# A change to a kernel

A Trainium2 kernel in raw Bass. Each change is traced through the code before it is run; then its result is given, and at the end why.

## The inputs

From the reference program:

~~~python
D_MODEL = 1024
BATCH = 1
SEQ = 256
DEPTH = 2
CHUNK = 64
Q_BLOCK = 128
LN_EPS = 1e-5
SB_HEADS = 8
SB_HEAD_DIM = 64
SB_WIDTH = SB_HEADS * SB_HEAD_DIM
RET_HEADS = 4
RET_HEAD_DIM = 128
RET_WIDTH = RET_HEADS * RET_HEAD_DIM
EVEN_IN = 3 * SB_WIDTH + 4 * RET_WIDTH
EVEN_MIX = SB_WIDTH + RET_WIDTH
DIFF_HEADS = 8
DIFF_HEAD_DIM = 64
DIFF_V_DIM = 2 * DIFF_HEAD_DIM
DIFF_QK = DIFF_HEADS * 2 * DIFF_HEAD_DIM
DIFF_VW = DIFF_HEADS * DIFF_V_DIM
ODD_IN = 2 * DIFF_QK + DIFF_VW
N_GROUPS = 4
EXPERTS_PER_GROUP = 8
N_EXPERTS = N_GROUPS * EXPERTS_PER_GROUP
TOP_K = 2
EXPERT_FF = 512
MOE_BLOCK = 128
N_EVEN = (DEPTH + 1) // 2
N_ODD = DEPTH // 2
GRID_W = 64
CTX_LEN = 256
N_MIXERS = 4
EPS = 1e-6
ROPE_THETA = 10000.0
NEG_INF = -1e30
HEAD_DIM = 64
D_FF = -(-(8 * D_MODEL) // (3 * 256)) * 256
SWA_HEADS = D_MODEL // HEAD_DIM
SWA_KV_HEADS = 4
SWA_WINDOW = 128
NA_HEADS = D_MODEL // HEAD_DIM
NA_KH = 8
NA_KW = 16
NA_QCB = 16
NA_SLAB = 2 * NA_KW
MLA_HEADS = 16
MLA_NOPE = 64
def setup_inputs(seed=0):
    out = dict(first_inputs(seed))
    for name, value in second_inputs(seed + 1).items():
        if name != "x":
            out[name + "_2"] = value
    return out
def setup_inputs(seed=0):
    import zlib
    import numpy as np
    out = dict(_drawn_inputs(seed))
    spreads = {}
    factors = {'b_ada': 2.813,
     'ret_gn_g': 8.0,
     'lambda_q1': 3.441,
     'lambda_k1': 5.108,
     'lambda_q2': 3.379,
     'lambda_k2': 4.735,
     'diff_subln_g': 8.0,
     'moe_b_group': 8.0,
     'moe_b_router': 5.877,
     'b_ada_2': 4.385,
     'g_mix_2': 8.0,
     'g_ffn_2': 2.67,
     'swa_g_q_2': 8.0,
     'swa_g_k_2': 8.0,
     'swa_sink_2': 8.0,
     'na_g_q_2': 8.0,
     'na_g_k_2': 8.0,
     'na_rpb_2': 8.0}
    for name, (base, spread) in spreads.items():
        noise = np.random.default_rng([zlib.crc32(name.encode()), seed]).standard_normal(out[name].shape)
        drawn = base * np.exp(spread * noise) if base else spread * noise
        out[name] = __import__('jax').numpy.asarray(drawn.astype(out[name].dtype))
    for name, factor in factors.items():
        out[name] = (out[name] * factor).astype(out[name].dtype)
    return out
~~~

## The kernel

This version passes the check below. Parts that the changes do not touch are left out, as marked.

~~~python
from contextlib import ExitStack
import numpy as np
import concourse.bass as bass
from concourse import mybir
F32 = mybir.dt.float32
I32 = mybir.dt.int32
ALU = mybir.AluOpType
ACT = mybir.ActivationFunctionType
AX_X = mybir.AxisListType.X
P = 128
D = 1024
KT = D // P
S = 256
# ... lines 14 to 28 left out
RING = 12
SPARE = 4
# ... lines 31 to 33 left out
GRP = 4
# ... lines 35 to 68 left out
X_BANKS, CTX_BANKS, ALL_BANKS = (0, 1, 2, 3, 4), (5, 6, 7), tuple(range(8))
CHUNKS = -(-FFT // 4)
U_DVE = 6
# ... lines 72 to 100 left out
def shape_constants():
# ... lines 102 to 155 left out
    half = 16
# ... lines 157 to 166 left out
def build(nc, a, out):
    ctx = ExitStack()
    with ctx:
        def sb(name, shape, dt=F32):
            return ctx.enter_context(nc.sbuf_tensor(name, shape, dt))
        def sem(name):
            return ctx.enter_context(nc.semaphore(name))
# ... lines 174 to 180 left out
        mod = sb("mod", [P, 4, 48, 2])
# ... lines 182 to 191 left out
        bank = [ctx.enter_context(nc.psum_tensor(f"bank{i}", [P, 512], F32)) for i in range(8)]
# ... lines 193 to 198 left out
        first = res[:, 1].rearrange("p k s -> p (k s)")
        decay = first[:, 0:1536].rearrange("p (h w) -> p h w", w=384)
        after = first[:, 1920:2048]
# ... lines 202 to 306 left out
        tile0, slot0 = {}, {}
        loads = []
        state = {"t": 0, "x": ALL_BANKS, "at": 0, "ctx": 0}
# ... lines 310 to 314 left out
        bank_of, nth, ahead = [], [], []
# ... lines 316 to 325 left out
        def x_banks(banks):
            state["x"], state["at"] = banks, 0
        def new_load(src, rel):
            r = order.pop(0)
            order.append(r)
            per_pos[r] += 1
            loads.append((r, per_pos[r], src, rel, last_on[r]))
            made_at.append(state["t"] - 0.5)
            last_on[r] = len(loads) - 1
# ... lines 335 to 349 left out
        def place_by_release(first, given_up):
# ... lines 351 to 361 left out
            def usable(n):
                early, late = n < phase_at[1, 0, 0], n >= given_up
# ... lines 364 to 374 left out
        def job(name, tiles, sources=(), release=None):
            tile0[name] = state["t"]
            slot0[name] = len(loads)
            for _ in range(tiles):
                new_tile(state["x"][state["at"] % len(state["x"])])
                state["at"] += 1
            for i, src in enumerate(sources):
                by_tile = release is None or i == len(sources) - 1
                new_load(src, ("tile", state["t"] - 1) if by_tile else ("down", release + i + 1))
        def panel(w, g):
            return [w[g, half].rearrange("p (k n) -> p k n", n=512) for half in range(2)]
        ada_nth = {}
        def ada_jobs(L, g0, g1):
            w = a["w_ada"][L] if L < 2 else a["w_ada_2"][L - 2]
            for g in range(g0, g1):
                ada_nth[L, g] = len(ada_nth)
                job(f"ada{L}.{g}", 1, panel(w, g))
        dot_at, dot_nth, down_at = {}, {}, {}
        def dot_jobs(L, s0, s1):
            w = a["w_ada_t"][L] if L < 2 else a["w_ada_2_t"]
            for i in range(s0, s1):
                dot_nth[L, i] = len(dot_nth) + 1
                dot_at[L, i] = len(loads)
                new_load(w[i if L < 2 else i - 8].rearrange("p (k n) -> p k n", n=D), ("dots", dot_nth[L, i]))
# ... lines 399 to 429 left out
        def ctx_ahead(blocks):
            for kind, i in todo:
                key, src = context_sources(kind, i)
# ... lines 433 to 441 left out
        def ctx_jobs(*point):
            n = ctx_plan(*point)
            points[point], todo[:n] = todo[:n], []
            for kind, i in points[point]:
                if kind == "head":
                    if i < HQ:
                        ctx_tile("S", i)
# ... lines 449 to 451 left out
                        ctx_tile("T", i - 3)
                elif kind != "sq":
                    ctx_tile(kind, i)
                key, src = context_sources(kind, i)
# ... lines 456 to 485 left out
        def winograd_jobs(name, g, sources):
            x0, y0, z0 = (0, 1, 2) if g % 2 == 0 else (3, 4, 5)
            tile0[name] = state["t"]
            slot0[name] = len(loads)
            for b in (x0, x0, x0, x0, y0, z0, z0):
                new_tile(b)
            for src in sources:
                new_load(src, ("tile", state["t"] - 1))
        def down_jobs(L):
            v = a["w_down_2"]
            tile0[f"down{L}"] = state["t"]
            for b in (6, 4, 5, 1, 7, 3, 2, 0):
                new_tile(b)
            for i in range(FFT // 2):
                down_at[L, i] = len(loads)
                new_load(v[L - 2, i].rearrange("p (k n) -> p k n", n=D), ("down", (L - 2) * TAIL + i + 1) if i < TAIL
# ... lines 502 to 521 stand in the diff
        job("sbS1", 4)
        job("even.4", 4, panel(a["even_w_in"][0], 4))
        dot_jobs(0, 20, 22)
        ada_jobs(2, 2, 3)
        job("sbR1", 4)
        job("even.5", 2, panel(a["even_w_in"][0], 5))
        dot_jobs(0, 22, 24)
        ada_jobs(2, 3, 4)
        job("sbO1", 2)
        job("retS", 4)
        job("even.6", 4, panel(a["even_w_in"][0], 6))
        job("adafin2a", 1)
        job("retO", 4)
        ada_jobs(2, 4, 6)
# ... lines 536 to 554 left out
        for part in "cef":
# ... lines 556 to 595 left out
        for part in "cef":
# ... lines 597 to 606 left out
        for L in (2, 3):
            w_in = a["swa_w_qkv_2"][0] if L == 2 else a["na_w_qkv_2"][0]
# ... lines 609 to 647 left out
            for g in range(2):
                job(f"out{L}.{g}", 4, panel(w_o, g))
            job(f"rms{L}b", 1)
            job(f"fill{L}b", 1)
            for g in range(GU_PANELS):
                winograd_jobs(f"gu{L}.{g}", g, panel(a["w_gate_up_2"][L - 2], g))
                if L == 2 and g < 10:
                    dot_jobs(3, 8 + g, 9 + g)
            down_jobs(L)
        place_by_release(ahead_at, phase_at[1, 4, "g"])
        assert all(loads[n][3][0] in ("phase", "context") for e in ends for _, n in e) and GRP == 4 and MAX_GROUPS <= 8
        SEQ = [(2 * (n // 2) + d, n % 2) for n in range(HQ) for d in range(2)]
        SB0 = {2: DIFF_HEADS, 3: DIFF_HEADS + len(SEQ)}
        NB = {2: 0, 3: 10}
        RMS_N = {2: (5, 6), 3: (7, 8)}
        U_N = {2: (26, 34), 3: (42, 50)}
# ... lines 664 to 670 stand in the diff
                return tile2["nrm", i]
            if i < 12:
                return tile0[f"in3.{1 + i // 4}"] + 2 * (i % 4) + 1
            return tile0["in3.4"] + (1, 2, 4, 5)[i % 4]
        def IT(g, i):
            if g < 5:
                return tile0[f"in3.{g}"] + (i if g < 1 else 2 * i if g < 4 else 3 * i)
            return tile0["in3.last" if i else "in3.5"]
# ... lines 679 to 682 left out
        def PT(name, product):
            return tile0[name] + W_TILES.index(product)
# ... lines 685 to 691 left out
        filled = [sem(f"bank{i}_filled") for i in range(8)]
        moved = [sem(f"bank{i}_moved") for i in range(8)]
        loaded = [sem(f"slot{i}_loaded") for i in range(RING + SPARE)]
# ... lines 695 to 703 left out
        dots_done = sem("modulation_dots_ready")
# ... lines 705 to 741 left out
        root_nth = {}
        LOGS, SILU, LOG, ROOT = "natural_log_exp_and_others", "silu_and_others", "natural_log", "sqrt_and_others"
# ... lines 744 to 750 stand in the diff
        c_z, c_e, c_p = sem("ctx_maxima"), sem("ctx_exponentials"), sem("ctx_probabilities")
        def is_filled(eng, t):
            eng.wait_ge(filled[bank_of[t]], nth[t])
        def is_moved(eng, t):
            eng.wait_ge(moved[bank_of[t]], nth[t])
        def T(name, i=0):
            return tile0[name] + i
        def B(t):
            return bank[bank_of[t]]
        block = ctx.enter_context(nc.Block())
        @block.sync
        def _(sp):
            def expert_load(l, e, ph, r, landed):
                at = slice(e, e + 1) if isinstance(e, int) else bass.ds(e - 1, 1)
                if ph < 4:
                    w = a["moe_w1"] if ph < 2 else a["moe_w3"]
                    src = w[l, at, ph % 2].rearrange("a p (k n) -> p (a k) n", n=512)
                else:
                    src = a["moe_w2"][l, at, ph - 4].rearrange("a p (k n) -> p (a k) n", n=D)
                dst = places[r].rearrange("p (k n) -> p k n", n=src.shape[2])
                sp.dma_start(dst, src).then_inc(landed, 16)
            def expert_id(at):
                return sp.value_load(info[0:1, at], min_val=1, max_val=N_EXPERTS)
            def left_over(l):
# ... lines 775 to 777 left out
                with sp.Fori(0, more) as i:
                    e = [expert_id(bass.ds(1 + RANKED + GRP * i + j, 1)) for j in range(GRP)]
                    for ph in range(6):
                        n, m0 = 6 * PASSES[l], RING + len(IN_LOOP[l])
                        if ph < 3:
                            twice = [GRP * ph + j for j in range(GRP) if GRP * ph + j < 2 * RING - m0]
                            freed, first = n + (max(twice) + m0) // GRP - 5, 1
                            for j in range(GRP):
# ... lines 786 to 788 left out
                                else:
                                    first = max(first, v)
                            if first < freed:
                                sp.wait_ge(m["phase"], 6 * i + first + (freed - first) * ((i + 7) >> 3))
                            else:
                                sp.wait_ge(m["phase"], 6 * i + first)
# ... lines 795 to 808 left out
            for n, (r, count, src, _, before) in enumerate(loads):
# ... lines 810 to 815 left out
                elif before is not None:
# ... lines 817 to 822 left out
                    elif kind == "dots":
                        sp.wait_ge(dots_done, v)
                    elif kind == "phase":
                        sp.wait_ge(moe[loads[before][2][0]]["phase"], v)
# ... lines 827 to 837 left out
                else:
                    dst = places[r].rearrange("p (k n) -> p k n", n=src.shape[2])
                    sp.dma_start(dst, src).then_inc(loaded[r], 16)
# ... lines 841 to 848 left out
        def _(pe):
            def open_tile(t):
                if ahead[t] is not None:
                    is_moved(pe, ahead[t])
                return B(t)
            def mm(o, l, r, start=True, stop=True):
                return pe.matmul(o, l, r, start=start, stop=stop, skip_group_check=True)
            def slot(n):
                r, count, src = loads[n][0:3]
                pe.wait_ge(loaded[r], 16 * count)
                return places[r].rearrange("p (k n) -> p k n", n=src.shape[2])
            def panel_slots(name):
                n = slot0[name]
                s0, s1 = slot(n), slot(n + 1)
                return lambda k: (s0, s1)[k // 4][:, k % 4]
            def ada(L, g0, g1):
                pe.wait_ge(condrep_done, 1)
                for g in range(g0, g1):
                    t = T(f"ada{L}.{g}")
                    b = open_tile(t)
                    w = panel_slots(f"ada{L}.{g}")
                    for k in range(KT):
                        j = k % 4
                        r = mm(b[32 * j:32 * j + 32, :], condrep[:, k, :], w(k), start=k < 4, stop=k >= 4)
                    r.then_inc(filled[bank_of[t]], 1)
# ... lines 874 to 880 stand in the diff
                    r = mm(b[:, 0:2 * (a1 - a0)], const[:, lo + 96 - 32 * q:lo + 224 - 32 * q],
                           adac[:, q, a0:a1].rearrange("p a c -> p (a c)"), start=q == 0, stop=q == 3)
                r.then_inc(filled[bank_of[t]], 1)
            def project(name, rhs, width, tiles=4, first_tile=0, w=None):
                w = w or panel_slots(name)
                for i in range(tiles):
                    t = T(name, first_tile + i)
                    b = open_tile(t)
                    for k in range(KT):
                        r = mm(b[:, 0:width], w(k)[:, P * i:P * i + P], rhs(k), start=k == 0, stop=k == KT - 1)
                    r.then_inc(filled[bank_of[t]], 1)
            def project_tokens(name, streams, c0, c1, first_tile=0, w=None):
                w = w or panel_slots(name)
                i = 0
                for s in range(streams):
                    for tb in range(2):
# ... lines 897 to 902 left out
                        r.then_inc(filled[bank_of[t]], 1)
            def one_tile(t, calls):
# ... lines 905 to 907 left out
                r.then_inc(filled[bank_of[t]], 1)
            def norm_sums(name):
# ... lines 910 to 921 left out
                r.then_inc(filled[bank_of[t]], 1)
# ... lines 923 to 931 left out
                r.then_inc(filled[bank_of[v]], 1)
                if name == "ln0b":
                    keep_clock("fill0b", 11)
            def keep_clock(name, n):
# ... lines 936 to 939 left out
                mm(b[:, 0:P], ones, ident).then_inc(filled[bank_of[t]], 1)
                mm(b[:, 0:P], ones, ident).then_inc(moved[bank_of[t]], 1)
            def modulated(n):
                seen = set()
                def rhs(k):
                    if k not in seen:
                        if n:
                            pe.wait_ge(u_act, KT * n - U_DVE + k + 1)
                        elif k < U_DVE:
                            pe.wait_ge(u_dve, k + 1)
                        else:
                            pe.wait_ge(u_act, k - U_DVE + 1)
                        seen.add(k)
                    return u[:, 0, k]
# ... lines 954 to 973 left out
            def ctx(*point):
                for kind, i in points[point]:
                    if kind == "rms":
# ... lines 977 to 980 left out
                        r.then_inc(filled[bank_of[ctile[kind, i]]], 1)
# ... lines 982 to 995 left out
                    elif kind == "head":
# ... lines 997 to 1005 left out
                            one_tile(ctile["S", i], lambda o: [
                                (o[:, S * b:S * b + S], cq[at, i // 2, P * b:P * b + P], keys) for b in range(2)])
                        if i % 2 and i >= 5:
                            pair = (i - 5) // 2
                            is_moved(pe, ctile["T", 2 * pair])
                            is_moved(pe, ctile["T", 2 * pair + 1])
# ... lines 1012 to 1015 left out
                        if 3 <= i < HQ + 3:
                            v = i - 3
                            pe.wait_ge(c_p, v + 1)
                            t = ctile["T", v]
# ... lines 1020 to 1024 left out
                            r.then_inc(filled[bank_of[t]], 1)
# ... lines 1026 to 1057 left out
            def square_sums(t, n_sq, width, squares):
                b = open_tile(t)
                for k in range(KT):
                    pe.wait_ge(sq_act, KT * (n_sq - 1) + k + 1)
                    r = mm(b[:, 0:width], ones, squares(k), k == 0, k == KT - 1)
# ... lines 1063 to 1072 stand in the diff
                        is_moved(pe, T("even.0", h // 2))
                        is_moved(pe, T("even.1", h // 2))
                        one_tile(T(f"sbS{b}", i), lambda o: [
# ... lines 1076 to 1085 left out
                def sb_values(b):
# ... lines 1087 to 1089 left out
                    for i in range(2):
# ... lines 1091 to 1093 left out
                        for tb, (lo, hi) in enumerate(((0, 256), (128, 256))):
                            for j in range(2):
                                h = 4 * b + 2 * i + j
                                src = sb_l[:, 2 * i + j, 0:256] if tb == 0 else sb_l[:, 2 * i + j, 256:384]
# ... lines 1098 to 1105 stand in the diff
                sb_sums(0)
                project("even.3", rhs, S)
                ada(2, 1, 2)
                sb_values(0)
                sb_scores(1)
                project("even.4", rhs, S)
                ada(2, 2, 3)
                sb_sums(1)
                project_tokens("even.5", 1, 0, 512)
                ada(2, 3, 4)
# ... lines 1116 to 1155 left out
            def odd():
                def scores(n):
                    maps = [open_tile(T(f"dS{n}", m)) for m in range(2)]
                    for lo, hi in ((0, 128), (128, 384)):
                        for m in range(2):
# ... lines 1161 to 1163 left out
                            if lo:
                                r.then_inc(filled[bank_of[T(f"dS{n}", m)]], 1)
# ... lines 1166 to 1182 left out
                for n in range(3, DIFF_HEADS + 4):
# ... lines 1184 to 1187 left out
                    if 3 <= n < DIFF_HEADS + 3:
# ... lines 1189 to 1192 left out
                        for c in range(3):
                            src = (0, 128, 256)[c]
                            r = pe.transpose(o[:, src:src + P], da[:, h % 2, src:src + P], ident)
                        r.then_inc(filled[bank_of[t]], 1)
# ... lines 1197 to 1228 left out
            def routing(l):
# ... lines 1230 to 1239 left out
                r.then_inc(filled[bank_of[t]], 1)
                if l == 0:
                    ada(1, 2, 4)
                def tokens_first(n0, n1):
                    for i in range(n0, n1):
# ... lines 1245 to 1249 left out
                        r.then_inc(filled[bank_of[t]], 1)
# ... lines 1251 to 1268 left out
            def spread_rows(l):
                pe.wait_ge(route_dve, 2 * l + 2)
                for i in range(2):
# ... lines 1272 to 1277 left out
                    r.then_inc(filled[bank_of[t]], 1)
            passes = {}
            def experts(l):
# ... lines 1281 to 1333 left out
                for i, ranks in enumerate(PASS_RANKS[l]):
                    experts = len(ranks)
                    def ranked(ph, j):
                        r, count = loads[phase_at[l, i, ph] + j][0:2]
                        pe.wait_ge(loaded[r], 16 * count)
# ... lines 1339 to 1357 left out
            def rms_sums(name, n_sq):
# ... lines 1359 to 1376 left out
                r.then_inc(filled[bank_of[t]], 1)
                keep_clock(1).then_inc(filled[bank_of[idle]], 1)
# ... lines 1379 to 1381 left out
                def rhs(k):
                    if k not in seen:
                        pe.wait_ge(u_act, base + k + 1)
                        seen.add(k)
                    return u[:, 0, k]
# ... lines 1387 to 1391 left out
            def rotate(i):
                pe.wait_ge(nrm_q, at2(i) + 1)
                src = wq[:, i] if i < 8 else kx[:, i - 8]
                one_tile(RT(i), lambda o: [(o[:, 0:S], K("rot"), src)])
            def scores(L, n):
                if L == 2:
                    pe.wait_ge(nrm_done, 3 + n // 2)
                tiles = [T(f"aS{L}.{n}", d) for d in range(2)]
                for t in tiles:
                    open_tile(t)
                for far in range(2):
                    for d in range(2):
# ... lines 1404 to 1413 left out
                        if far:
                            r.then_inc(filled[bank_of[tiles[d]]], 1)
# ... lines 1416 to 1423 left out
            def attention(L):
                for n in range(2, HQ + 5):
# ... lines 1426 to 1446 left out
                    if 2 <= n < HQ + 2:
                        v = n - 2
                        for d in range(2):
# ... lines 1450 to 1455 left out
                            r.then_inc(filled[bank_of[t]], 1)
                for pair in range(HQ // 2):
                    is_moved(pe, T(f"aO{L}.{pair}"))
            def ffn(L):
# ... lines 1460 to 1465 left out
                def product(g, name, w, rhs):
# ... lines 1467 to 1472 left out
                    r.then_inc(filled[bank_of[t]], 1)
                def half(g, i):
                    s = slot(slot0[f"gu{L}.{g}"] + i)
                    return lambda k, c: s[:, k, 2 * P * c:2 * P * c + 2 * P]
                def early(g):
# ... lines 1478 to 1503 left out
                def part(name, i, lhs, rhs, tiles=4):
# ... lines 1505 to 1531 left out
                for i in range(TAIL):
# ... lines 1533 to 1545 left out
                    part("p4b", i, w[:, 1, 768:1024], e[:, 2], 2).then_inc(down_used, 1)
                ends = [operands(i) for i in range(TAIL, FFT // 2)]
                def last(name, lhs, rhs, tiles=4):
# ... lines 1549 to 1552 left out
                    r.then_inc(filled[bank_of[t]], 1)
# ... lines 1554 to 1565 left out
            def second(L):
# ... lines 1567 to 1599 left out
                else:
# ... lines 1601 to 1609 left out
                    for i in range(2):
                        t = IT(4, i)
                        o = open_tile(t)
                        for part in range(2):
                            for k in range(4 * part, 4 * part + 4):
                                r = mm(o[:, :], u[:, 0, k, P * i:P * i + P], w(k), k == 0, k == KT - 1)
                            if part:
                                r.then_inc(filled[bank_of[t]], 1)
# ... lines 1618 to 1648 left out
        def _(act):
# ... lines 1650 to 1687 left out
            def modulate(L, half):
                act.wait_ge(mod_done, MOD_N[L, half])
                for k in range(U_DVE, KT):
                    f(u[:, 0, k], x[:, k], ACT.Identity, scale=mod[:, L, 24 * half + 8 + k, 0:1],
                      bias=mod[:, L, 24 * half + k, 0:1]).then_inc(u_act, 1)
                cnt["u"] += U_DVE
            def modulate_norm(name, L, half):
                n = NORM[name]
                which, at = NORM_AHEAD[L, half]
                act.wait_ge(mod_done, MOD_N[L, half])
                for k in range(KT):
                    act.wait_ge(norm_done, KT * (n - 1) + k + 1)
                    f(u[:, 0, k], x[:, k], ACT.Identity, scale=mod[:, L, 24 * half + 8 + k, 0:1],
                      bias=mod[:, L, 24 * half + k, 0:1]).then_inc(u_act, 1)
                for k in range(KT):
                    act.wait_ge(u_act, KT * n - U_DVE + k + 1)
# ... lines 1704 to 1711 left out
            def ctx(*point):
                for kind, i in points[point]:
# ... lines 1714 to 1722 left out
                    elif kind == "rms":
                        L, half = divmod(4 + i, 2)
                        inverse_root(ctile[kind, i], crow, S, D, "eps_rms")
                        act.wait_ge(mod_done, MOD_N[L, half])
                        for k in range(KT):
                            act.wait_ge(c_cent, KT * i + k + 1)
                            f(uc[:, k], uc[:, k], ACT.Identity, bias=mod[:, L, 24 * half + k, 1:2]).then_inc(c_u, 1)
# ... lines 1730 to 1757 left out
                            t = ctile["S", i]
                            if i >= 4:
                                is_filled(act, ctile["T", i - 4])
# ... lines 1761 to 1771 left out
                            copy_tile(ctile["T", v], cpT[:, v % 2].rearrange("p a s -> p (a s)"), 512)
# ... lines 1773 to 1800 left out
            def even():
                modulate(0, 0)
                act.dma_start(first, a["first"]).then_inc(first_in, 16)
# ... lines 1804 to 1917 left out
            def rms(L, half, name):
# ... lines 1919 to 1932 left out
                act.wait_ge(mod_done, MOD_N[L, half])
                for k in range(KT):
                    cnt["cent"] += 1
                    act.wait_ge(cent_done, cnt["cent"])
                    f(u[:, 0, k], u[:, 0, k], ACT.Identity, bias=mod[:, L, 24 * half + k, 0:1]).then_inc(u_act, 1)
            def head_norms(L):
                def square(i):
                    j = at2(i) if L == 2 else i
                    if L == 3 and i < 8:
                        src = nq[:, i]
                        is_moved(act, IT(i // 4, i % 4))
                    elif L == 3:
                        src = nk[:, i - 8]
                        is_moved(act, IT(i // 4, i % 4))
                    else:
                        src = wq[:, i] if i < 8 else kx[:, i - 8]
# ... lines 1949 to 1951 left out
                    f(nsq(j), src, ACT.Square).then_inc(nsq_done, 1)
# ... lines 1953 to 2045 left out
            act.dma_start(cols[:, :], a["cols"]).then_inc(cols_in, 16)
            act.dma_start(const[:, 0:2 * P], a["const"][:, 0:2 * P]).then_inc(ident_in, 16)
            table(SILU)
# ... lines 2049 to 2060 stand in the diff
            experts(1)
            second(2)
            second(3)
        @block.vector
        def _(dve):
            cnt = {"chain": 0, "cent": 0, "sums": 0, "squares": 0}
            def step(ins):
                cnt["chain"] += 1
                ins.then_inc(chain_v, 1)
                dve.wait_ge(chain_v, cnt["chain"])
            tt, ts, stt = dve.tensor_tensor, dve.tensor_scalar, dve.scalar_tensor_tensor
            def ada(L, g0, g1):
                for g in range(g0, g1):
                    t = T(f"ada{L}.{g}")
                    if ada_nth[L, g]:
                        dve.wait_ge(chain_adac, ada_nth[L, g])
                    is_filled(dve, t)
                    dve.transpose(adaT[:, :], B(t)[:, :]).then_inc(moved[bank_of[t]], 1)
                    is_moved(dve, t)
                    v = adaT[:, :].rearrange("p (a q r) -> p q a r", a=4, q=4)
                    for c in range(2):
                        r = dve.tensor_copy(adac[:, :, 4 * g:4 * g + 4, c], v[:, :, :, 8 * c + (8 if L >= 2 else 0)])
# ... lines 2083 to 2089 stand in the diff
                   ALU.add).then_inc(moved[bank_of[t]], 1)
                is_moved(dve, t)
                if L:
                    scales(L, part)
# ... lines 2094 to 2100 left out
            def dots(L, s0, s1):
                n = {0: 0, 1: 0 if s0 < 8 else 1, 3: 2}[L]
                for i in range(s0, s1):
                    r, count = loads[dot_at[L, i]][0:2]
                    dve.wait_ge(loaded[r], 16 * count)
                    for c in range(2):
                        w = places[r][:, D * c:D * c + D]
                        v = dve.tensor_tensor_reduce(out=w, in0=w, in1=spread_in[n], scale=1.0,
                                                     scalar=C("b_ada", 48 * L + 2 * i + c, 1), op0=ALU.mult, op1=ALU.add,
                                                     accum_out=mod[:, L, 2 * i + c, 0:1])
                    v.then_inc(dots_done, 1)
            def dots_ready(L, part):
                dve.wait_ge(dots_done, dot_nth[L, 7 if part == "a" else 23])
                scales(L, part)
            def fold(scale, shift, which, at):
# ... lines 2116 to 2119 left out
                ts(g, g, ALPHA, None, ALU.mult)
                return ts(b, b, ALPHA, None, ALU.mult)
            def scales(L, part):
                if L < 2 and part == "b":
                    ts(mod[:, L, 16:24, 0], mod[:, L, 16:24, 0], 1.0, None, ALU.add)
# ... lines 2125 to 2131 stand in the diff
                else:
                    g = C(name, KT * (L - 2), KT).unsqueeze(2).broadcast_to([P, KT, 2])
                    w = 1 if (L, part) == (3, "b") else 2
# ... lines 2135 to 2142 stand in the diff
                dve.tensor_copy(o, B(t)[:, 0:width]).then_inc(moved[bank_of[t]], 1)
            def ctx(*point):
                for kind, i in points[point]:
                    if kind == "rms":
                        L, half = divmod(4 + i, 2)
                        root_ready(ctile[kind, i])
                        for k in range(KT):
                            stt(uc[:, k], hc[:, k], mod[:, L, 24 * half + 8 + k, 1:2], crow, ALU.mult,
# ... lines 2151 to 2156 left out
                    elif kind == "head":
# ... lines 2158 to 2170 left out
                        if i < HQ:
                            t = ctile["S", i]
# ... lines 2173 to 2176 left out
                            ts(sm[:, 4:6], sm[:, 0:2], C("sink", i, 1), -1.0, ALU.max, ALU.mult).then_inc(c_z, 1)
# ... lines 2178 to 2200 left out
            def token_norm(name):
                t, v, n = T(name), T(name, 1), NORM[name]
                def centre(k0, k1):
                    v = x[:, k0:k1]
                    tt(v, v, mrow.unsqueeze(1).broadcast_to([P, k1 - k0, S]), ALU.subtract).then_inc(centred, k1 - k0)
# ... lines 2206 to 2209 left out
                ts(mrow, B(t)[:, 0:S], 1.0 / D, None, ALU.mult).then_inc(moved[bank_of[t]], 1)
# ... lines 2211 to 2216 left out
                ts(vrow, vrow, 0.0, None, ALU.max).then_inc(var_done, 1)
# ... lines 2218 to 2236 left out
            def add_mixer(L):
# ... lines 2238 to 2241 left out
                for g in range(2):
# ... lines 2243 to 2253 left out
                    if L == 0 and g == 0:
                        ada_sums(2, "b")
            def even():
# ... lines 2257 to 2260 left out
                dve.wait_ge(ident_in, 16)
                spread(0, 0)
                dve.tensor_copy(condrep[:, :, 0:8], cond[:, 0:8].unsqueeze(2).broadcast_to([P, KT, 8]))
# ... lines 2264 to 2281 stand in the diff
                    for i in range(4):
                        t = T(f"sbS{b}", i)
                        is_filled(dve, t)
# ... lines 2285 to 2287 left out
                    step(ts(sb_t, sb_z, 0.0, None, ALU.max))
# ... lines 2289 to 2292 left out
                def sb_exponents(b):
                    for i in range(4):
                        t = T(f"sbR{b}", i)
                        is_filled(dve, t)
                        tt(sb_z[:, i], sb_z[:, i], B(t)[:, 0:384], ALU.subtract).then_inc(moved[bank_of[t]], 1)
# ... lines 2298 to 2314 stand in the diff
                for i in range(4):
                    copy_tile(T("even.3", i), rq[:, i], S)
                ada(2, 1, 2)
                sb_distances(1)
                dots(0, 20, 21)
                sb_softplus(1)
                dots(0, 21, 22)
                ada(2, 2, 3)
                sb_exponents(1)
                dots(0, 22, 24)
                dots_ready(0, "b")
                ada(2, 3, 4)
# ... lines 2327 to 2359 left out
            def odd():
# ... lines 2361 to 2375 left out
                for n in range(DIFF_HEADS + 2):
# ... lines 2377 to 2379 left out
                    if n < DIFF_HEADS:
# ... lines 2381 to 2394 left out
                        ts(sm[:, 4:8], sm[:, 0:4], -slope(n), None, ALU.mult).then_inc(soft_z, 1)
                    if 1 <= n <= DIFF_HEADS:
# ... lines 2397 to 2399 left out
                        ts(sm[:, 14:16], sm[:, 14:16], tiny[:, 5:6], None, ALU.mult).then_inc(soft_r, 1)
# ... lines 2401 to 2425 left out
            def routing(l):
# ... lines 2427 to 2486 left out
                ts(by_rank, K("iota")[E, 0:RANKED], rk[E], None, ALU.is_equal).then_inc(order_ready, 1)
# ... lines 2488 to 2508 left out
                ts(columns[:, 96:128], above[E], nblk[E], None, ALU.mult).then_inc(order_ready, 1)
# ... lines 2510 to 2532 left out
                ts(end, B(t)[:, 96:128], start_ / BLK, None, ALU.add).then_inc(moved[bank_of[t]], 1)
# ... lines 2534 to 2559 left out
            def experts(l):
# ... lines 2561 to 2575 left out
                def one_pass(i, ctx):
# ... lines 2577 to 2589 left out
                    ts(dest, dest, -float(P), None, ALU.add).then_inc(m["step"], 1)
# ... lines 2591 to 2626 left out
            def rms(L, half, name):
# ... lines 2628 to 2630 left out
                elif L == 2:
                    for k in range(KT):
                        dve.wait_ge(sq_act, KT * NORM["ln1b"] + k + 1)
                        ts(x[:, k], x[:, k], C("ln2_g", KT + k, 1), C("ln2_b", KT + k, 1), ALU.mult, ALU.add).then_inc(x_dve, 1)
# ... lines 2635 to 2643 left out
            def sum_squares(L, half, k):
                sqv = W(0, KT, S)
                dve.wait_ge(sq_act, KT * (RMS_N[L][half] - 1) + k + 1)
# ... lines 2647 to 2656 left out
            def shift(L, n):
# ... lines 2658 to 2675 left out
                ts(sm[:, :, 4], sm[:, :, 1], -1.0, None, ALU.mult).then_inc(soft_z, 2)
# ... lines 2677 to 2707 left out
            def attention(L):
                def norm(n):
# ... lines 2710 to 2714 left out
                    for d in range(2):
                        z = zbuf[L][(2 * n + d) % 6]
                        ts(z, z, sm[:, d, 11:12], None, ALU.mult).then_inc(soft_p, 1)
# ... lines 2718 to 2727 left out
            def slot_loaded(n):
                r, count, src = loads[n][0:3]
                dve.wait_ge(loaded[r], 16 * count)
# ... lines 2731 to 2762 left out
            def ffn(L):
# ... lines 2764 to 2837 left out
                def add(k, at, v, done):
                    stt(x[:, k, at], v, mod[:, L, 40 + k, 0:1], x[:, k, at], ALU.mult, ALU.add).then_inc(done, 1)
# ... lines 2840 to 2883 left out
        def _(pool):
            def route_weights(l):
                if l:
                    is_filled(pool, T("route0"))
                v = wroute[:, :].rearrange("p (k n) -> p k n", n=36)
# ... lines 2889 to 2894 stand in the diff
                is_filled(pool, T("sbR1", h))
            pool.dma_start(hc, a["ctx"]).then_inc(second_in, 16)
            pool.dma_start(dist, a["first"][:, 1536:1920]).then_inc(second_in, 16)
# ... lines 2898 to 2907 left out
PANELS = ["w_ada", "w_ada_2", "even_w_in", "even_w_out", "odd_w_in", "odd_w_out", "moe_w1", "moe_w3", "w_gate_up_2",
          "swa_w_qkv_2", "swa_w_o_2", "na_w_qkv_2", "na_w_o_2"]
def lay_out(inputs):
# ... lines 2911 to 2933 left out
    const, first, rope = shape_constants()
# ... lines 2935 to 2961 left out
    qc, kc, step = row % GRID_W, np.arange(GRID_W)[None, None, :], np.arange(6)[None, :, None]
# ... lines 2963 to 2980 left out
~~~

## The check

Each version is built for the chip and then run in the instruction-level simulator with its race detector on. The run must end, and the outputs must be finite and agree with the reference within bounds. A version can fail by a data race, a semaphore race, a deadlock, NaN or inf, wrong values, a read of memory that it has not written, or a refusal by the build. The simulator fills memory that was never written with NaN and refuses most reads of bytes that still belong to an earlier tile. The race detector takes semaphore waits and drains, with what follows from them, as order. Queue order serves between TensorE's matmuls and transposes, except in the row-tile case below; on another engine it does not order a compute instruction's write after an earlier compute instruction's read, whatever the distance. It also counts as data races, when nothing orders them, two engines on one PSUM bank and 32-partition quadrant, reads included; two matmuls from different row tiles of one tiling mode into one bank and quadrant; and two Pool instructions in which different Q7 cores both read or both write the same 16 partitions, the cores being counted from each operand's start partition. A wait on an engine's compute instruction covers its earlier compute instructions. Most reads of SBUF or PSUM bytes last written under another tensor's name are refused, padding included.

## Change 1, to the kernel above

~~~diff
--- before.py
+++ after.py
@@ -502,20 +502,45 @@
                          else ("tile", state["t"] - 1))
                 if L == 2 and 1 <= i < 7:
                     dot_jobs(3, 17 + i, 18 + i)
+        def block_load(name, w, g, half):
+            part_at[name, half] = len(loads)
+            new_load(w[g, half].rearrange("p (k n) -> p k n", n=512), ("tile", tile0[name] + 3))
+        part_at = {}
+        w_in = a["even_w_in"][0]
         job("spread0", 2)
-        ada_jobs(0, 0, 2)
-        dot_jobs(0, 4, 8)
+        ada_jobs(0, 0, 1)
+        dot_jobs(0, 4, 6)
         job("adafin0a", 1)
-        job("even.0", 4, panel(a["even_w_in"][0], 0))
-        dot_jobs(0, 8, 12)
-        job("even.1", 4, panel(a["even_w_in"][0], 1))
-        dot_jobs(0, 12, 16)
+        job("even.0", 4)
+        block_load("even.0", w_in, 0, 0)
+        job("ada0.1", 1)
+        job("adafin0h", 1)
+        x_banks((2, 3, 0, 1))
+        job("even.1", 4)
+        block_load("even.1", w_in, 1, 0)
+        dot_jobs(0, 6, 7)
+        slot0["ada0.1"] = len(loads)
+        ada_nth[0, 1] = len(ada_nth)
+        for src in panel(a["w_ada"][0], 1):
+            new_load(src, ("tile", tile0["ada0.1"]))
+        dot_jobs(0, 7, 8)
+        block_load("even.0", w_in, 0, 1)
+        block_load("even.1", w_in, 1, 1)
+        x_banks((4, 5, 6, 7, 2, 3, 0, 1))
         job("sbS0", 4)
         job("even.2", 2, panel(a["even_w_in"][0], 2))
-        dot_jobs(0, 16, 18)
+        dot_jobs(0, 8, 12)
+        slot0["even.3"] = len(loads)
+        for src in panel(a["even_w_in"][0], 3):
+            new_load(src, ("tile", 0))
+        dot_jobs(0, 12, 18)
         ada_jobs(2, 0, 1)
         job("sbR0", 4)
-        job("even.3", 4, panel(a["even_w_in"][0], 3))
+        early = slot0["even.3"]
+        job("even.3", 4)
+        slot0["even.3"] = early
+        for n in (early, early + 1):
+            loads[n] = (*loads[n][0:3], ("tile", state["t"] - 1), loads[n][4])
         dot_jobs(0, 18, 20)
         ada_jobs(2, 1, 2)
         job("sbO0", 2)
@@ -664,7 +689,7 @@
         NORM = {"ln0a": 1, "ln0b": 2, "ln1a": 3, "ln1b": 4}
         NORM_AHEAD = {(0, 1): ("ln1", 0), (1, 0): ("ln2", 0), (1, 1): ("ln1", 1)}
         MOD_N = {(0, 0): 1, (0, 1): 2, (2, 0): 3, (2, 1): 4, (1, 0): 5, (1, 1): 6, (3, 0): 7, (3, 1): 8}
-        SUMMED = {(0, 0): (0, 8), (1, 0): (0, 16), (2, 0): (0, 16), (2, 1): (16, 48), (3, 0): (0, 16)}
+        SUMMED = {(0, 0): (0, 4), (0, "h"): (4, 8), (1, 0): (0, 16), (2, 0): (0, 16), (2, 1): (16, 48), (3, 0): (0, 16)}
         spread_in = [chid.rearrange("p a s -> p (a s)"), X(0, D), chid.rearrange("p a s -> p (a s)")]
         def NT(L, i):
             if L == 2:
@@ -744,7 +769,7 @@
         wsum_done, tsum_done = sem("weight_sums_ready"), sem("token_sums_ready")
         gate_done, hidden_done, x_done = sem("gate_ready"), sem("hidden_ready"), sem("residual_by_ffn")
         x_part = sem("residual_in_part")
-        x_in = sem("input_loaded")
+        x_in, rest_in = sem("input_loaded"), sem("rest_of_input_loaded")
         c_sq, c_cent, c_u = sem("ctx_squares"), sem("ctx_scaled"), sem("ctx_modulated")
         c_nsq, c_nrm, c_nsq3, c_nrm3 = (sem(f"ctx_{n}") for n in (
             "head_squares", "head_normed", "second_key_squares", "second_key_normed"))
@@ -874,7 +899,7 @@
             def ada_sums(L, part):
                 t = T(f"adafin{L}{part}")
                 b = open_tile(t)
-                a0, a1 = SUMMED[L, part == "b"]
+                a0, a1 = SUMMED[L, part if part == "h" else part == "b"]
                 pe.wait_ge(chain_adac, 1 + ada_nth[L, a1 // 4 - 1])
                 lo = CONST["quad"][0]
                 for q in range(4):
@@ -1063,10 +1088,19 @@
                 r.then_inc(filled[bank_of[t]], 1)
             def even():
                 spread(0)
-                ada(0, 0, 2)
+                ada(0, 0, 1)
                 pe.wait_ge(const_in, 16)
                 ada_sums(0, "a")
                 rhs = modulated(0)
+                def channels(name, half, tiles):
+                    w = slot(part_at[name, half])
+                    for i in tiles:
+                        t = T(name, i)
+                        b = B(t) if half else open_tile(t)
+                        for k in range(4 * half, 4 * half + 4):
+                            r = mm(b[:, 0:S], w[:, k % 4][:, P * i:P * i + P], rhs(k), start=k == 0, stop=k == KT - 1)
+                        if half:
+                            r.then_inc(filled[bank_of[t]], 1)
                 def sb_scores(b):
                     for i in range(4):
                         h = 4 * b + i
@@ -1098,8 +1132,14 @@
                                 calls.append((o[64 * j:64 * j + 64, lo:hi], sv[:, tb, 64 * h:64 * h + 64], src,
                                               tb == 0, tb == 1))
                         one_tile(t, lambda o: calls)
-                project("even.0", rhs, S)
-                project("even.1", rhs, S)
+                channels("even.0", 0, range(4))
+                channels("even.1", 0, range(1))
+                ada(0, 1, 2)
+                channels("even.1", 0, range(1, 2))
+                ada_sums(0, "h")
+                channels("even.1", 0, range(2, 4))
+                channels("even.0", 1, range(4))
+                channels("even.1", 1, range(4))
                 sb_scores(0)
                 project_tokens("even.2", 1, 0, 512)
                 ada(2, 0, 1)
@@ -2049,12 +2089,15 @@
             act.wait_ge(cols_in, 16)
             f(cond[:, :], cols[:, 0:24], ACT.Silu).then_inc(chain_a, 1)
             spread(0)
-            act.wait_ge(loaded[loads[3][0]], 16)
+            act.wait_ge(loaded[loads[1][0]], 16)
             act.dma_start(const[:, 2 * P:CONST_W], a["const"][:, 2 * P:CONST_W]).then_inc(const_in, 16)
-            act.wait_ge(loaded[loads[5][0]], 16)
-            act.dma_start(x, a["x"]).then_inc(x_in, 16)
+            act.wait_ge(loaded[loads[2][0]], 16)
+            act.dma_start(x[:, 0:4], a["x"][:, 0:4]).then_inc(x_in, 16)
+            act.wait_ge(loaded[loads[6][0]], 16)
+            act.dma_start(x[:, 4:8], a["x"][:, 4:8]).then_inc(rest_in, 16)
             act.wait_ge(const_in, 16)
             act.wait_ge(x_in, 16)
+            act.wait_ge(rest_in, 16)
             even()
             experts(0)
             odd()
@@ -2083,7 +2126,7 @@
                     r.then_inc(chain_adac, 1)
             def ada_sums(L, part):
                 t = T(f"adafin{L}{part}")
-                a0, a1 = SUMMED[L, part == "b"]
+                a0, a1 = SUMMED[L, part if part == "h" else part == "b"]
                 is_filled(dve, t)
                 bias = C("b_ada", 48 * L + a0, a1 - a0).unsqueeze(2).broadcast_to([P, a1 - a0, 2])
                 tt(mod[:, L, a0:a1], B(t)[:, 0:2 * (a1 - a0)].rearrange("p (a c) -> p a c", c=2), bias,
@@ -2125,7 +2168,8 @@
                 at, name = (8, "g_mix") if part == "a" else (32, "g_ffn")
                 if L < 2:
                     n = 8 if part == "a" else 16
-                    r = ts(mod[:, L, at:at + n, 0], mod[:, L, at:at + n, 0], 1.0, None, ALU.add)
+                    first = at + 4 if (L, part) == (0, "a") else at
+                    r = ts(mod[:, L, first:at + n, 0], mod[:, L, first:at + n, 0], 1.0, None, ALU.add)
                     if (L, part) != (0, "a"):
                         step(r)
                         r = fold(mod[:, L, at:at + 8, 0], mod[:, L, at - 8:at, 0], *NORM_AHEAD[L, int(part == "b")])
@@ -2135,8 +2179,8 @@
                     r = stt(mod[:, L, at:at + 8, 0:w], mod[:, L, at:at + 8, 0:w], 1.0, g[:, :, 0:w], ALU.add, ALU.mult)
                 r.then_inc(mod_done, 1)
                 dve.wait_ge(mod_done, MOD_N[L, int(part == "b")])
-            def modulate():
-                for k in range(U_DVE):
+            def modulate(k0, k1):
+                for k in range(k0, k1):
                     ts(u[:, 0, k], x[:, k], mod[:, 0, 8 + k, 0:1], mod[:, 0, k, 0:1], ALU.mult, ALU.add).then_inc(u_dve, 1)
             def copy_tile(t, o, width):
                 is_filled(dve, t)
@@ -2264,18 +2308,25 @@
                 dve.tensor_copy(condrep[:, :, 8:16], cond[:, 8:16].unsqueeze(2).broadcast_to([P, KT, 8]))
                 dve.tensor_copy(condrep[:, :, 16:32], cond[:, 16:24].unsqueeze(2).broadcast_to([P, KT, 16]))\
                    .then_inc(condrep_done, 1)
-                ada(0, 0, 2)
+                ada(0, 0, 1)
                 dve.wait_ge(cols_in, 16)
                 spread_ready(0)
                 dots(0, 4, 6)
                 ada_sums(0, "a")
-                dots(0, 6, 8)
+                dve.wait_ge(dots_done, dot_nth[0, 5])
+                step(ts(mod[:, 0, 8:12, 0], mod[:, 0, 8:12, 0], 1.0, None, ALU.add))
+                dve.wait_ge(x_in, 16)
+                modulate(0, 4)
+                dots(0, 6, 7)
+                ada(0, 1, 2)
+                dots(0, 7, 8)
+                ada_sums(0, "h")
                 dots_ready(0, "a")
+                dve.wait_ge(rest_in, 16)
+                modulate(4, U_DVE)
                 step(ts(tiny[:, 8:9], C("swa_gq"), 0.125, None, ALU.mult))
                 step(ts(tiny[:, 9:10], C("na_gq"), 0.125, None, ALU.mult))
                 dve.wait_ge(const_in, 16)
-                dve.wait_ge(x_in, 16)
-                modulate()
                 def sb_distances(b):
                     if b:
                         is_filled(dve, T("sbO0", 1))
@@ -2298,17 +2349,16 @@
                     for i in range(4):
                         is_moved(dve, T(f"sbR{b}", i))
                     dve.tensor_copy(tiny[:, 90:91], tiny[:, 91:92]).then_inc(sb_a, 1)
-                dots(0, 8, 12)
                 for i in range(4):
                     copy_tile(T("even.1", i), sk[:, i], S)
-                dots(0, 12, 14)
+                dots(0, 8, 9)
                 sb_distances(0)
-                dots(0, 14, 15)
+                dots(0, 9, 11)
                 sb_softplus(0)
-                dots(0, 15, 16)
+                dots(0, 11, 13)
                 for i in range(2):
                     copy_tile(T("even.2", i), sv[:, i], 512)
-                dots(0, 16, 18)
+                dots(0, 13, 18)
                 ada(2, 0, 1)
                 sb_exponents(0)
                 dots(0, 18, 20)
@@ -2889,6 +2939,7 @@
                 pool.dma_start(v[:, :, 0:4], a["moe_w_group"][l].rearrange("(k p) n -> p k n", p=P)).then_inc(wroute_in, 16)
                 pool.dma_start(v[:, :, 4:36], a["moe_w_router"][l].rearrange("(k p) n -> p k n", p=P))\
                     .then_inc(wroute_in, 16)
+            is_moved(pool, T("even.1", 3))
             route_weights(0)
             for h in range(4):
                 is_moved(pool, T("retS", h))
~~~

### Trace

1. The diff, hunk by hunk.
- Job list: `even.0`/`even.1` weights become four half loads, `ada0.1` moves later, `adafin0h` is new, banks are named by `x_banks`, and `even.3` loads move ahead with a placeholder release.
- `SUMMED` splits (0,8) into (0,4) and (4,8).
- New semaphore `rest_in`.
- PE: `ada_sums` key, new `channels`, new order.
- ACT: `const` and `x` DMAs wait on loads 1, 2 and 6; `x` arrives in two pieces.
- DVE: `scales` starts at `at + 4`, `modulate(k0, k1)`, new order of `dots`, `ada` and sums.
- Pool: a wait before `route_weights(0)`.

2. Banks. With `ALL_BANKS` from at=0: `spread0` takes 0,1; `ada0.0` 2; `adafin0a` 3; `even.0` 4,5,6,7; `ada0.1` 0; `adafin0h` 1. Then `even.1` takes 2,3,0,1; `sbS0` 4-7; `even.2` 2,3; `ada2.0` 0; `sbR0` 1,4,5,6; `even.3` 7,2,3,0; `ada2.1` 1. Per bank, does PE issue in creation order? Bank 0: spread, `ada(0, 1, 2)`, `even.1` tile 2. Bank 1: spread, `ada_sums(0, "h")`, `even.1` tile 3. Bank 2: `ada0.0`, `even.1` tile 0. Bank 3: `adafin0a`, `even.1` tile 1. All agree with `nth`, and `open_tile` waits for the prior occupant. From `sbS0` on the order is the old rotation with banks renamed.

3. Does a split accumulation survive? `channels(..., 0, ...)` issues k=0..3 with start only at k=0; half 1 issues k=4..7 without start and increments `filled` once. The PSUM page says `first_mm` clears only its own bank and quadrants. The intervening starts for `even.0` go to banks 2,0,3,1, never 4-7. `even.1` tile 2 opens bank 0 after `ada0.1` is moved, and no later start touches it before half 1. The sums stay intact. Half 1 uses `B(t)` without another wait, and no reader touches the tile before `filled`.

4. PE against DVE, for a cycle. PE: ada0.0, adafin0a, even.0 half 0 (`u_dve` 1..4), even.1 tile 0, ada0.1, tile 1, adafin0h, tiles 2 and 3, then half 1 with k=4,5 on `u_dve` 5,6 and k=6,7 on `u_act` 1,2. DVE: ada0.0, dots 4,5, adafin0a, `modulate(0, 4)`, dots 6, ada0.1, dots 7, adafin0h, `dots_ready`, `modulate(4, U_DVE)`. DVE's wait on ada0.1 needs PE to have `u_dve` 4 and bank 2 free; both come earlier on DVE. PE's tile 3 needs `adafin0h` moved, which DVE does after dots 7. ACT needs `mod_done` 1, set by `dots_ready(0, "a")`. No cycle.

5. Numbers of `chain_adac`. `ada_nth[0, 0]` is 0; `ada_nth[0, 1] = len(ada_nth)` gives 1 before `ada2.0` gets 2. Part "a" has a1=4, so PE waits 1; "h" has a1=8, so it waits 2. `adac` columns 4:8 are written while PE may read 0:4, which are disjoint. ada2.0 rewrites 0:4 after DVE waited for `adafin0a` filled, and ada2.1 rewrites 4:8 after `adafin0h` filled. `adaT` reuse is covered by `dve.wait_ge(chain_adac, ada_nth[L, g])`.

6. Modulation values. Dots i writes `mod` 2i and 2i+1: dots 4,5 give 8..11 and dots 6,7 give 12..15. The `step(ts(mod[:, 0, 8:12, 0]...` adds one after `dots_done` 2. `scales(0, "a")` then has first=12, n=8, so it adds one to 12:16. Each scale gets exactly one. Shifts 0:4 are waited through `is_moved(dve, t)` in `ada_sums`, and 4:8 likewise in "h". For L=1, `first` is `at`, unchanged. The local name `first` hides the outer view only inside `scales`, where no printed line uses that view.

7. The key `SUMMED[L, part if part == "h" else part == "b"]`: "a" yields (0, False), equal to (0, 0); "h" exists. The bias has 4 columns by 2, and the PSUM read is 0:8, matching PE's output. With L=0 no `scales` call follows.

8. Arrival of `x`. DVE k=0..3 follows `x_in`, k=4,5 follows `rest_in`. ACT waits for both before `even()`, so k=6,7 are safe. Neither DMA depends on DVE or PE beyond `spread0` and first loads already issued. Readers in left-out lines of other engines cannot be checked; DVE and ACT themselves hold both waits.

9. Ring order. Loads: 0,1 ada0.0; 2,3 dots 4,5; 4 even.0 half 0; 5 even.1 half 0; 6 dots 6; 7,8 ada0.1; 9 dots 7; 10,11 second halves; 12,13 even.2; 14-17 dots 8-11; 18,19 even.3; 20-25 dots 12-17; 26,27 ada2.0; 28,29 dots 18,19; 30,31 ada2.1. The initial `order` list is left out; a cycle of `RING` = 12 is taken.
Load 16 waits for load 4's release, `even.0` tile 3 filled, which needs loads up to 10. Load 17 needs `even.1`, up to 11. Load 21 needs dots 7. Loads 24,25 need `even.2`, fed by 12,13. Load 28 needs dots 10, load 16. Load 30 reuses load 18's slot.

10. Can load 30 start over live `even.3` weights through ("tile", 0)? The tuple is rewritten to `("tile", state["t"] - 1)` right after `job("even.3", 4)`, while `src, rel` are consumed later by SP through `loads[before]`. So it waits for `even.3` tile 3. PE gets there with ada2.0 (26,27); DVE needs 28,29 at most before copying. All precede 30. `slot0["even.3"]` is restored to 18 for `panel_slots`.

11. DVE dots order: 4,5,6,7, then 8, 9-10, 11-12, 13-17, 18-19, the same sequence as `dot_nth`, so the SP `dots_done` releases keep their meaning. Dots 12 is load 20, whose own wait is for ada0.1 (load 8). `copy_tile` of `even.2` comes after dots 12; `even.2` feeds nothing that loads up to 20 need.

12. Early write of `u`: `modulate(0, 4)` now precedes ada0.1 and dots. Could `u` share bytes with `condrep`, `adaT` or `chid`? Dots 8 onward and ada2.0 read those while `u` was already live in the passing order, so their contents must be disjoint.

13. ACT waits on `loaded[...] >= 16` for loads 1, 2, 6 are first uses of their slots. The second DMA on load 6's slot follows `dots_done` 3, itself after DVE saw 16, so the increments are ordered. Pool waits `moved[1] >= 3`, which DVE supplies when copying `even.1`; DVE needs nothing from Pool's routing weights before that in printed lines.

14. `moved` on banks 0 and 1 may come from ACT for `spread0` and from DVE afterwards. PE opens the second tile only after the first increment, so they are chained.

15. Weighing: no fault was found in the printed lines. The riskiest access is the reuse of `even.3` slots under a placeholder release, closed by `loads[n] = (*loads[n][0:3], ("tile", state["t"] - 1), loads[n][4])`; next is the split accumulation, closed by separate banks. What remains is the shifted bank phase for later left-out jobs, guarded by `ahead`. The forecast is a pass.

Verdict before the run: it passes the check (chance of passing: 80 in 100).

### Result

The version passed the check.

## Why change 1 passed

A near version failed with a semaphore race:

~~~text
SemaphoreRace: DVE (I-13859) waits for semaphore $234 input_loaded >= 16, which can be met by Activation (I-11774) (incremented it to 16) and also by Activation (I-11776) (incremented it to 32): on hardware the wait may pass after either.
~~~

From that version to this one:

~~~diff
--- before.py
+++ after.py
@@ -770,5 +770,5 @@
         gate_done, hidden_done, x_done = sem("gate_ready"), sem("hidden_ready"), sem("residual_by_ffn")
         x_part = sem("residual_in_part")
-        x_in = sem("input_loaded")
+        x_in, rest_in = sem("input_loaded"), sem("rest_of_input_loaded")
         c_sq, c_cent, c_u = sem("ctx_squares"), sem("ctx_scaled"), sem("ctx_modulated")
         c_nsq, c_nrm, c_nsq3, c_nrm3 = (sem(f"ctx_{n}") for n in (
@@ -2095,7 +2095,8 @@
             act.dma_start(x[:, 0:4], a["x"][:, 0:4]).then_inc(x_in, 16)
             act.wait_ge(loaded[loads[6][0]], 16)
-            act.dma_start(x[:, 4:8], a["x"][:, 4:8]).then_inc(x_in, 16)
+            act.dma_start(x[:, 4:8], a["x"][:, 4:8]).then_inc(rest_in, 16)
             act.wait_ge(const_in, 16)
-            act.wait_ge(x_in, 32)
+            act.wait_ge(x_in, 16)
+            act.wait_ge(rest_in, 16)
             even()
             experts(0)
@@ -2322,5 +2323,5 @@
                 ada_sums(0, "h")
                 dots_ready(0, "a")
-                dve.wait_ge(x_in, 32)
+                dve.wait_ge(rest_in, 16)
                 modulate(4, U_DVE)
                 step(ts(tiny[:, 8:9], C("swa_gq"), 0.125, None, ALU.mult))
~~~

The easiest place to break is the split load of `x`. ACT issues two DMAs for it, with no wait by ACT on the first one's completion between them. DVE is meant to start on `x[:, 0:4]` without waiting for the rest.

The kernel gives each DMA its own semaphore: `.then_inc(x_in, 16)` and `.then_inc(rest_in, 16)`. DVE waits `dve.wait_ge(x_in, 16)` before `modulate(0, 4)` and `dve.wait_ge(rest_in, 16)` before `modulate(4, U_DVE)`. ACT waits for both before `even()`. Each wait therefore has exactly one increment that can meet it.

The near version put both increments on `x_in`. Its message says that DVE's wait for `input_loaded >= 16` can be met by the increment to 16 and also by the one to 32. That wait is the one before `modulate(0, 4)`; DVE's other wait on `x_in` in the near version is for 32. ACT's wait on load 6 does not hold the second DMA back until DVE has passed its wait.

The message states the checker's rule. The DMA page (`engines/05-dma-engines.md`) gives the chip's reason: a DMA's up to 16 engines finish independently, so with two in flight on one semaphore the second can fill the first's count. Harm from the near version on a chip is not run.

The trace in hindsight. The forecast was right. Step 8 decided the `x` question: it pairs columns 0 to 3 with `x_in` and 4 and 5 with `rest_in`. It does not say why two semaphores are needed, which is what the near run shows.

One clause of step 5 is false: PE cannot be reading `adac` columns 0:4 while DVE writes 4:8 for `ada0.1`, because DVE first waits for `adafin0a` to be filled in `ada_sums(0, "a")`. The conclusion of that step stands.

Step 13 holds for load 6: `dots_done` 3 orders the slot's refill after DVE's wait, and so after the increment that ACT's wait counts, which is enough. For loads 1 and 2 step 13 writes out no such chain; their releases, the filled tile of `ada0.0` and `dots_done` 1, give the same order.

Step 9 assumes the unseen `order`, step 14 guesses at who moves `spread0`, and step 12 infers disjoint buffers from the earlier kernel. The pass settles these for the checker only.

To carry over. When one load is split into two DMAs whose halves are awaited separately, check that each wait can be met by only one increment: give each DMA in flight its own semaphore, or order the second increment after the first wait or after the first increment.
